# A change to a kernel

A Trainium2 kernel in raw Bass. Each change is traced through the code before it is run; then its result is given, and at the end why.

## The inputs

From the reference program:

~~~python
D_MODEL = 1024
BATCH = 1
SEQ = 256
DEPTH = 2
GRID_W = 64
WIN_H_MAX = 8
WIN_W = 16
COL_BLOCK = 16
COL_SLAB = 32
NA_HEADS = 8
NA_HEAD_DIM = 64
NA_WIDTH = NA_HEADS * NA_HEAD_DIM
GLA_HEADS = 4
GLA_DK = 64
GLA_DV = 128
GLA_QK_WIDTH = GLA_HEADS * GLA_DK
GLA_V_WIDTH = GLA_HEADS * GLA_DV
GLA_GATE_RANK = 16
GLA_TAU = 16.0
GLA_CHUNK = 64
MIX_WIDTH = NA_WIDTH + GLA_V_WIDTH
IN_SPLITS = (NA_WIDTH, NA_WIDTH, NA_WIDTH,
             GLA_QK_WIDTH, GLA_QK_WIDTH,
             GLA_V_WIDTH, GLA_V_WIDTH,
             GLA_GATE_RANK, GLA_GATE_RANK)
IN_WIDTH = sum(IN_SPLITS)
D_FF = 2816
EPS = 1e-6
NEG_INF = -1e30
D_MIX = D_MODEL
HEAD_DIM = 64
FOX_WIDTH = D_MIX // 4
DIL_WIDTH = D_MIX // 4
HGRN_WIDTH = D_MIX // 2
FOX_HEADS = FOX_WIDTH // HEAD_DIM
DIL_HEADS = DIL_WIDTH // HEAD_DIM
HGRN_EXPAND = 128
HGRN_HEADS = HGRN_WIDTH // HGRN_EXPAND
HGRN_VDIM = HGRN_WIDTH // HGRN_HEADS
HGRN_FDIM = HGRN_HEADS * HGRN_EXPAND
HGRN_CHUNK = 64
Q_BLOCK = 128
def setup_inputs(seed=0):
    out = dict(first_inputs(seed))
    for name, value in second_inputs(seed + 1).items():
        if name != "x":
            out[name + "_2"] = value
    return out
def setup_inputs(seed=0):
    import zlib
    import numpy as np
    out = dict(_drawn_inputs(seed))
    spreads = {}
    factors = {'ffn1_norm': 3.252,
     'na_gain': 2.78,
     'b_gate_f': 3.546,
     'b_gate_b': 3.711,
     'gla_gain': 5.325,
     'ffn2_norm': 5.462,
     'ffn1_norm_2': 4.959,
     'mix_norm_2': 3.894,
     'hgrn_lower_bounds_2': 33.114,
     'hgrn_out_norm_2': 27.297,
     'ffn2_norm_2': 5.774,
     'final_norm_2': 8.327}
    for name, (base, spread) in spreads.items():
        noise = np.random.default_rng([zlib.crc32(name.encode()), seed]).standard_normal(out[name].shape)
        drawn = base * np.exp(spread * noise) if base else spread * noise
        out[name] = jnp.asarray(drawn.astype(out[name].dtype))
    for name, factor in factors.items():
        out[name] = (out[name] * factor).astype(out[name].dtype)
    return out
~~~

## The kernel

This version passes the check below. Parts that the changes do not touch are left out, as marked.

~~~python
import numpy as np
import concourse.bass as bass
from concourse import mybir
from contextlib import ExitStack
F32 = mybir.dt.float32
F32R = mybir.dt.float32r
BF16 = mybir.dt.bfloat16
I32 = mybir.dt.int32
U8 = mybir.dt.uint8
ALU = mybir.AluOpType
ACT = mybir.ActivationFunctionType
AX = mybir.AxisListType
P = 128
T = 256
D = 1024
KC = D // P
FF = 2816
GROUPS = FF // 256
LAYERS = 2
UNIT = 2048
# ... lines 21 to 26 left out
MIX = [MIX1, MIX2]
TOKEN_MAJOR = {"gv0", "gv1", "nv0", "nv1", "hi0", "hi1", "fv", "dv"}
STEPS = ["diag", 32, 16, 8, 4, 2, 1, 64, 128]
MASKED = [32, 16, 8, 4, 2, 1, 64]
SPAN_AFTER = [{i + 3: i for i in range(9)}, {i + 4: i for i in range(9)}]
# ... lines 32 to 39 stand in the diff
def col_source(b, name):
    if b == 0:
        base = {"nq": 0, "nk": 512, "nv": 1024, "gq": 1536, "gk": 1792, "gv": 2048, "gr": 2560}
    else:
        base = {"fq": 0, "fk": 256, "fv": 512, "dq": 772, "dk": 1028, "dv": 1284,
# ... lines 45 to 47 left out
OUT_PAIRS = [2, 3, 0, 1]
def build(nc, stream0, stream1, stream2, xt, params, final_gain, code_w, gate_w, forget_w, rpb,
          lower, positions, forget_bias, c_square, c_level, c_col, c_att, c_freq, c_sel, c_reset, out):
    ctx = ExitStack()
    with ctx:
        def sb(name, shape, dt=F32):
            return ctx.enter_context(nc.sbuf_tensor(name, shape, dt))
        def sem(name):
            return ctx.enter_context(nc.semaphore(name))
# ... lines 57 to 62 left out
        h_hi = sb("h_hi", [P, KC, T], F32R)
        h_lo = sb("h_lo", [P, KC, T], F32R)
        scratch = sb("scratch", [P, 2, 512])
        act_hi = sb("act_hi", [P, 2, T], F32R)
        act_lo = sb("act_lo", [P, 2, T], F32R)
        rs = sb("rs", [P, T])
        square = sb("square", [P, 2, P])
        ident, ones = square[:, 0, :], square[:, 1, :]
# ... lines 71 to 76 left out
        par = sb("par", [P, PN])
# ... lines 78 to 90 left out
        def part(at, *shape):
            n = 1
            for k in shape:
                n *= k
            names = "abcd"[:len(shape)]
            view = arena[:, at:at + n]
            if len(shape) == 1:
                return view
            return view.rearrange(f"p ({' '.join(names)}) -> p {' '.join(names)}",
# ... lines 100 to 105 stand in the diff
        dec = part(6144, 4, T)
        decay_A = part(7168, 2, 4, T)
        pT = part(9216, 2, 512)
        codes, cw = part(9216, T), part(9216 + T, KC, 32)
        qk1, qks1 = part(10240, 2, 2, T), part(11264, 2, 2, T)
        qk2, qks2 = part(10240, 2, 4, T), part(12288, 2, 4, T)
        gw = part(12288, 512)
# ... lines 113 to 116 left out
        fc = part(15360, 2, T)[0:4]
        sel = sb("sel", [4, 4])
        bank = [ctx.enter_context(nc.psum_tensor(f"bank{i}", [P, 512], F32)) for i in range(8)]
        PB, PD, PX = bank[0:2], bank[2:6], bank[6:8]
        consts_loaded, x_loaded, small_loaded, bias_loaded = sem("consts_loaded"), sem("x_loaded"), sem("small_loaded"), sem("bias_loaded")
        mask2_loaded = sem("mask2_loaded")
        raw_ready = [sem(f"raw_ready{s}") for s in range(3)]
# ... lines 124 to 130 stand in the diff
        evicted = sem("evicted")
        code_ready, code_copied, z_ready, z_copied = sem("code_ready"), sem("code_copied"), sem("z_ready"), sem("z_copied")
        logit_ready, softplus_ready = sem("logit_ready"), sem("softplus_ready")
        d_ready, e_ready, qks_ready, span_ready, span_copied = sem("d_ready"), sem("e_ready"), sem("qks_ready"), sem("span_ready"), sem("span_copied")
        o_ready, o_sq, o_ms, o_rs = sem("o_ready"), sem("o_sq"), sem("o_ms"), sem("o_rs")
        mix_ready, mixhi_ready, mixlo_ready = sem("mix_ready"), sem("mixhi_ready"), sem("mixlo_ready")
        score_ready, max_ready, exp_ready, p_ready = sem("score_ready"), sem("max_ready"), sem("exp_ready"), sem("p_ready")
        pt_ready, pt_copied, head_ready, head_copied = sem("pt_ready"), sem("pt_copied"), sem("head_ready"), sem("head_copied")
        nsq, nms, nrs = sem("nsq"), sem("nms"), sem("nrs")
        rot_ready, rot_done, lb_step, ang_ready, trig_ready = sem("rot_ready"), sem("rot_done"), sem("lb_step"), sem("ang_ready"), sem("trig_ready")
        const_set, stored, bias_masked = sem("const_set"), sem("stored"), sem("bias_masked")
        layer_par = sem("layer_par")
        gsilu, rg_done = sem("gsilu"), sem("rg_done")
        heads_done = sem("heads_done")
        span_seen, load_issued = sem("span_seen"), sem("load_issued")
        forget_ready, sig_ready = sem("forget_ready"), sem("sig_ready")
        def use(b, L, s, off):
            return b * LAYERS * SLOT_USES[0][s] + L * SLOT_USES[b][s] + off
# ... lines 149 to 156 stand in the diff
            return 6 * b + 3 * L + j
        def unit_no(b, L, i):
            return b * LAYERS * len(MIX1) + L * len(MIX[b]) + i
        def ffn_no(b, L, j, g):
# ... lines 161 to 166 stand in the diff
            def load(s, n):
                place, unit = sp.snap(n % RAW), sp.snap(n)
                sp.wait_ge(lo_done[s], n + 1)
                sp.sem_inc(load_issued, 1)
                sp.wait_ge(raw_ready[s], 16 * n + 16)
                sp.sem_inc(load_issued, 1)
# ... lines 173 to 185 stand in the diff
                    for i in range(len(MIX[b]) + UNITS_OUT):
                        load(*mix_use(b, L, i))
                    ffn(b, L, 1)
            sp.wait_ge(x_ready, 4 * 14 + 4)
            sp.dma_start(out, x[:, :, :]).then_inc(stored, 16)
            sp.wait_ge(stored, 16)
# ... lines 192 to 236 left out
        def _(pe):
            mm = nc.tensor.matmul
            def ready(s, n):
                pe.wait_ge(lo_done[s], n + RAW + 1)
            def column_unit(dst, s, token_major, first_norm=None):
                hi, lo = w_hi[s], w_lo[s]
                for c in range(2):
                    for k in range(KC):
                        if first_norm is not None and c == 0 and k % 2 == 0:
                            pe.wait_ge(hlo_ready, 4 * first_norm + k // 2 + 1)
                        o = dst[:, c * T:(c + 1) * T]
                        if token_major:
                            tok = slice(c * P, (c + 1) * P)
                            w = slice(k * 256, (k + 1) * 256)
                            trio = [(h_hi[:, k, tok], hi[:, w]), (h_hi[:, k, tok], lo[:, w]), (h_lo[:, k, tok], hi[:, w])]
                        else:
                            w = slice(k * 256 + c * P, k * 256 + (c + 1) * P)
                            trio = [(hi[:, w], h_hi[:, k, :]), (hi[:, w], h_lo[:, k, :]), (lo[:, w], h_hi[:, k, :])]
                        for j, (a, r) in enumerate(trio):
                            last = mm(o, a, r, start=(k == 0 and j == 0), stop=(k == KC - 1 and j == 2))
                return last
            def row_unit(s, chunks_hi, chunks_lo, final=False):
                for k in range(2):
                    for c in range(KC):
                        w = slice(k * D + c * P, k * D + (c + 1) * P)
                        o = PD[c // 2][:, (c % 2) * T:(c % 2 + 1) * T]
                        for j, (a, r) in enumerate(((w_hi[s], chunks_hi[:, k, :]), (w_hi[s], chunks_lo[:, k, :]), (w_lo[s], chunks_hi[:, k, :]))):
                            last = mm(o, a[:, w], r, start=False, stop=final and k == 1 and j == 2 and c % 2 == 1)
                return last
# ... lines 266 to 299 stand in the diff
                pe.wait_ge(qks_ready, base + 1)
                if t >= 1:
                    pe.wait_ge(span_copied, base)
                src = (qk1, qk2)[b] if kind == "diag" else (qks1, qks2)[b]
                for j in range(2):
                    if b == 1 and kind == 128 and j == 1:
                        continue
                    for hd in range(4):
# ... lines 308 to 311 left out
                        tt = 1 - j if kind == 128 else j
                        o, at = (hd % 2, 2 * j + hd // 2) if b == 0 else (j, hd)
                        last = mm(PD[o][:, at * P:(at + 1) * P], src[rows, 1, ch, j * P:(j + 1) * P],
                                  src[rows, 0, ch, tt * P:(tt + 1) * P], start=True, stop=True)
                last.then_inc(span_ready, 1)
            def recurrence_out(b, L):
                pe.wait_ge(span_copied, len(STEPS) * (layer_no(b, L) + 1))
                for hd in range(4):
# ... lines 320 to 322 left out
                    if b == 0:
                        mm(o[:, at:at + T], v0, decay_A[:, 0, hd, :], start=True, stop=False)
                        last = mm(o[:, at:at + T], v1, decay_A[:, 1, hd, :], start=False, stop=True)
                    else:
                        mm(o[:, at:at + P], v0, decay_A[:, 0, hd, 0:P], start=True, stop=True)
                        mm(o[:, at + P:at + T], v0, decay_A[:, 0, hd, P:T], start=True, stop=False)
                        last = mm(o[:, at + P:at + T], v1, decay_A[:, 1, hd, P:T], start=False, stop=True)
                last.then_inc(o_ready, 1)
            def recurrence_norm(b, L):
                pe.wait_ge(max_ready, 8 * layer_no(b, L) + 8)
                pe.wait_ge(o_sq, layer_no(b, L) + 1)
                for i in range(2):
                    last = mm(PX[i][:, :], ones, dec[:, 2 * i:2 * i + 2, :], start=True, stop=True)
                last.then_inc(o_ms, 1)
            def scores(b, L, i):
# ... lines 338 to 346 left out
                for e in range(2):
# ... lines 348 to 350 left out
                    last = mm(o[:, 0:T], aq[rows, hp, q], ak[rows, hp, :], start=True, stop=not fox)
                    if fox:
                        hd = 2 * hp + e
                        mm(o[:, 0:T], sel[:, hd:hd + 1].to_broadcast((4, P)), fc[:, 1, :], start=False, stop=False)
                        last = mm(o[:, 0:T], fc[:, 0, q], sel[:, hd:hd + 1].to_broadcast((4, T)), start=False, stop=True)
                last.then_inc(score_ready, 1)
            def transposes(b, L, i):
# ... lines 358 to 361 left out
                for n in range(4):
                    last = nc.tensor.transpose(PD[2][:, n * P:(n + 1) * P], scratch[:, i % 2, n * P:(n + 1) * P], ident)
                last.then_inc(pt_ready, 1)
            def heads(b, L, i):
# ... lines 366 to 370 left out
                for e in range(2):
                    for kt in range(2):
                        last = mm(PD[3][64 * e:64 * e + 64, 0:P], av[:, kt, hp * P + 64 * e:hp * P + 64 * e + 64],
                                  pT[:, i % 2, (2 * e + kt) * P:(2 * e + kt + 1) * P], start=(kt == 0), stop=(kt == 1))
                last.then_inc(head_ready, 1)
            def mixing(b, L):
                nn = norm_no(b, L, 1)
                mean_square(nn)
# ... lines 379 to 385 stand in the diff
                for i, name in enumerate(MIX[b]):
                    s, n = mix_use(b, L, i)
                    ready(s, n)
                    if i >= 2:
                        pe.wait_ge(evicted, unit_no(b, L, i) - 1)
                    column_unit(PB[i % 2], s, name in TOKEN_MAJOR, split_no(b, L, 1) if i == 0 else None).then_inc(used[s], 1)
                    if b == 0 and i == 0:
                        pe.wait_ge(code_copied, L + 1)
                        for c in range(4):
                            last = mm(PD[c // 2][:, (c % 2) * T:(c % 2 + 1) * T], gw[0:32, c * P:(c + 1) * P], codes[0:32, :],
                                      start=True, stop=True)
                        last.then_inc(z_ready, 1)
# ... lines 398 to 408 left out
                    elif b == 1 and i == ROTATE_AFTER:
                        transposes(b, L, 2)
                        pe.wait_ge(max_ready, 8 * layer_no(b, L) + 3)
# ... lines 412 to 424 left out
                if b == 0:
                    pe.wait_ge(nsq, L + 1)
                    for c in range(4):
                        last = mm(PX[0][:, 0:T], ones, dec[:, c, :], start=(c == 0), stop=(c == 3))
                    last.then_inc(nms, 1)
                for i, pair in enumerate(OUT_PAIRS):
                    pe.wait_ge(mixlo_ready, 4 * layer_no(b, L) + i + 1)
# ... lines 432 to 435 left out
                    row_unit(s, h_hi[:, 2 * pair:2 * pair + 2, :], h_lo[:, 2 * pair:2 * pair + 2, :], final=i == 3).then_inc(used[s], 1)
            for s in range(3):
                pe.sem_inc(used[s], 1)
            pe.wait_ge(const_set, 2)
            pe.wait_ge(consts_loaded, 16 * N_CONSTS)
            for b in range(2):
# ... lines 442 to 445 left out
                mean_square(norm_no(b, LAYERS, 0))
        @block.scalar
        def _(act):
            fn = nc.scalar.activation
            def split(s, n):
# ... lines 451 to 465 stand in the diff
                act.drain()
# ... lines 467 to 490 stand in the diff
                name = MIX[b][i]
                slot, n = mix_use(b, L, i)
                act.wait_ge(used[slot], n + 2)
                src = PB[i % 2][:, :]
                kind, half = name[:2], int(name[2]) if len(name) > 2 else 0
                two = src.rearrange("p (c t) -> p c t", c=2)
                pair, cols = slice(2 * half, 2 * half + 2), slice(256 * half, 256 * half + 256)
                scale = 0.125 if kind in ("nq", "gq", "fq", "dq") else 1.0
                if kind == "nq":
                    for c in range(2):
                        dst = aq[:, 2 * half + c, :]
                        rev = bass.AP(tensor=dst.tensor, offset=dst.offset + 63, ap=[dst.ap[0], [64, 4], [-1, 64]])
                        ins = fn(rev, src[:, c * T:(c + 1) * T].rearrange("p (r c) -> p r c", c=64), ACT.Copy, scale=scale)
                    ins.then_inc(evicted, 1)
# ... lines 505 to 507 left out
                if kind == "hg":
                    fn(rg[:, pair, :], two, ACT.Exp, scale=-1.0).then_inc(evicted, 1)
# ... lines 510 to 515 left out
                fn(dst, two, ACT.Copy, scale=scale).then_inc(evicted, 1)
# ... lines 517 to 521 left out
            def softplus(t, z, no):
# ... lines 523 to 527 left out
                fn(t, t, ACT.Ln, bias=1.0).then_inc(softplus_ready, 1)
            def span_exp(b, L, t):
                act.wait_ge(d_ready, (len(STEPS) - 1) * layer_no(b, L) + t)
                fn(dec[:, :, :], dec[:, :, :], ACT.Exp, scale=(1 / 16, 1.0)[b]).then_inc(e_ready, 1)
            def recurrence_squares(b, L):
                act.wait_ge(o_ready, layer_no(b, L) + 1)
                for i in range(2):
                    ins = fn(dec[:, 2 * i:2 * i + 2, :].rearrange("p a b -> p (a b)"), PD[i][:, :], ACT.Square)
                ins.then_inc(o_sq, 1)
            def recurrence_rs(b, L):
                act.wait_ge(o_ms, layer_no(b, L) + 1)
                for i in range(2):
                    fn(cum[:, 2 * i:2 * i + 2, :].rearrange("p a b -> p (a b)"), PX[i][:, :], ACT.Ln, bias=eps[:, :], scale=1.0 / P)
                act.drain()
                fn(cum[:, :, :], cum[:, :, :], ACT.Exp, scale=-0.5).then_inc(o_rs, 1)
            def mixing(b, L):
# ... lines 544 to 552 stand in the diff
                else:
                    softplus(scratch[0:4, 0, 0:T], fc[:, 0, :], LAYERS + 2 * L)
                def softmax(i):
                    no = 8 * lno + i
                    act.wait_ge(max_ready, no + 1)
                    for e in range(2):
                        fn(scratch[:, i % 2, e * T:(e + 1) * T], scratch[:, i % 2, e * T:(e + 1) * T], ACT.Exp,
                           bias=stat[:, i % 2, e:e + 1], accum_out=stat[:, i % 2, 2 + e:3 + e])
                    act.drain().then_inc(exp_ready, 1)
                def copy_pt(i):
# ... lines 563 to 566 left out
                    fn(pT[:, i % 2, :], PD[2][:, :], ACT.Copy).then_inc(pt_copied, 1)
                def copy_head(i):
# ... lines 569 to 572 left out
                    if b == 0:
                        rev = bass.AP(tensor=dst.tensor, offset=dst.offset + 63, ap=[dst.ap[0], [64, 2], [-1, 64]])
                        fn(rev, PD[3][:, 0:P].rearrange("p (r c) -> p r c", c=64), ACT.Copy).then_inc(head_copied, 1)
                    else:
                        fn(dst, PD[3][:, 0:P], ACT.Copy).then_inc(head_copied, 1)
                def split_mixed(k):
                    act.wait_ge(mix_ready, 4 * lno + k + 1)
                    pair = OUT_PAIRS[k]
# ... lines 581 to 587 stand in the diff
                        softplus(dec[:, :, :], qk2[:, 1, :, :], LAYERS + 2 * L + 1)
                        act.wait_ge(gsilu, L + 1)
                        fn(qk2[:, 1, :, :], qk2[:, 1, :, :], ACT.Exp)
                        fn(qks2[:, 0, :, :], qks2[:, 0, :, :], ACT.Exp)
                        act.drain()
                        fn(qks2[:, 0, :, :], qks2[:, 0, :, :], ACT.Ln, bias=1.0).then_inc(rg_done, 1)
# ... lines 594 to 622 left out
                    split_mixed(k)
                if b == 0:
                    act.drain()
                    fn(dec[:, :, :], h[:, 0:4, :], ACT.Square).then_inc(nsq, 1)
                    act.wait_ge(nms, L + 1)
# ... lines 628 to 634 stand in the diff
            act.wait_ge(lb_step, 1)
            fn(lbt[:, 0:2, :], lbt[:, 0:2, :], ACT.Exp).then_inc(lb_step, 1)
            act.wait_ge(lb_step, 3)
            fn(lb_all[:, :, 0, :], lb_all[:, :, 0, :], ACT.Ln, scale=2.0 ** 40)
            fn(lb_all[:, :, 1, :], lb_all[:, :, 2, :], ACT.Ln).then_inc(lb_step, 1)
# ... lines 640 to 646 left out
        def _(dve):
            v = nc.vector
            tt, ts, stt = v.tensor_tensor, v.tensor_scalar, v.scalar_tensor_tensor
            def wide(ap, *shape):
                return ap.to_broadcast(shape)
            def split(s, n):
# ... lines 653 to 660 stand in the diff
                    ins = stt(h[:, k, :], x[:, k, :], gain(col, k), rs[:, :], ALU.mult, ALU.mult)
                    if k % 2:
                        ins.then_inc(h_ready, 1)
                for k in range(4):
                    dve.wait_ge(hhi_ready, 4 * sn + k + 1)
                    two = slice(2 * k, 2 * k + 2)
                    tt(h_lo[:, two, :], h[:, two, :], h_hi[:, two, :].bitcast(F32), ALU.subtract).then_inc(hlo_ready, 1)
            def update(s, n, scale):
                dve.wait_ge(used[s], n + 2)
                for k in range(4):
                    two = x[:, 2 * k:2 * k + 2, :].rearrange("p a b -> p (a b)")
# ... lines 672 to 705 stand in the diff
            def less(dst, a, r):
                shape = tuple(dst.shape)
                a = a if tuple(a.shape) == shape else wide(a, *shape)
                r = r if tuple(r.shape) == shape else wide(r, *shape)
                return tt(dst, a, r, ALU.subtract)
            def chunk(ap, c):
                return ap[:, :, 64 * c:64 * c + 64]
            def span_decay(b, L, t):
# ... lines 714 to 717 left out
                if m <= 32:
# ... lines 719 to 721 left out
                    ins = less(halves(fk, m)[0], ref, lo)
                    if b == 0:
                        lo, up = halves(bx, m)
                        ref = up[:, :, 0:1]
                        less(halves(fq, m)[0], ref, lo)
                        ins = less(halves(fk, m)[1], up, ref)
                elif m == 64:
                    for a in range(2):
                        v.tensor_copy(chunk(fq, 2 * a + 1), chunk(fx, 2 * a + 1))
                        ins = less(chunk(fk, 2 * a), ft[:, :, 2 * a:2 * a + 1], chunk(fx, 2 * a))
                        if b == 0:
                            less(chunk(fq, 2 * a), bt[:, :, 2 * a:2 * a + 1], chunk(bx, 2 * a))
                            ins = v.tensor_copy(chunk(fk, 2 * a + 1), chunk(bx, 2 * a + 1))
                else:
                    def add(dst, a, r):
# ... lines 737 to 822 left out
            def hgrn_gates(L):
# ... lines 824 to 835 left out
                tt(mn, mn, mx, ALU.subtract).then_inc(gsilu, 1)
# ... lines 837 to 842 left out
            def recurrence_out(b, L):
                lno = layer_no(b, L)
# ... lines 845 to 850 left out
                dve.wait_ge(o_rs, lno + 1)
# ... lines 852 to 855 left out
                for k in range(2):
                    tt(h[:, 4 + 2 * k:6 + 2 * k, :], h[:, 4 + 2 * k:6 + 2 * k, :], rg[:, 2 * k:2 * k + 2, :], ALU.mult)\
                        .then_inc(mix_ready, 1)
            def mixed_lo(lno, k):
                dve.wait_ge(mixhi_ready, 4 * lno + k + 1)
                two = slice(2 * OUT_PAIRS[k], 2 * OUT_PAIRS[k] + 2)
                tt(h_lo[:, two, :], h[:, two, :], h_hi[:, two, :].bitcast(F32), ALU.subtract).then_inc(mixlo_ready, 1)
# ... lines 863 to 871 stand in the diff
                        y, t = (aq, ak)[i][:, 2:4, :], scratch[:, 1, :].rearrange("p (c t) -> p c t", c=2)
                        tt(t, PX[i][:, :].rearrange("p (c t) -> p c t", c=2), wide(cos_sin[:, 1:2, :], P, 2, T), ALU.mult)
                        tt(y, y, wide(cos_sin[:, 0:1, :], P, 2, T), ALU.mult)
                        dve.drain()
                        tt(y, y, t, ALU.add).then_inc(rot_done, 1)
                        dve.drain()
                def masked(i):
# ... lines 879 to 893 left out
                    ts(stat[:, i % 2, 0:2], stat[:, i % 2, 4:6], -1.0, None, ALU.mult).then_inc(max_ready, 1)
                def normalise(i):
                    no = 8 * lno + i
                    dve.wait_ge(exp_ready, no + 1)
                    v.reciprocal(stat[:, i % 2, 2:4], stat[:, i % 2, 2:4])
                    dve.drain()
                    for e in range(2):
                        sc = scratch[:, i % 2, e * T:(e + 1) * T]
                        ins = ts(sc, sc, stat[:, i % 2, 2 + e:3 + e], None, ALU.mult)
                    ins.then_inc(p_ready, 1)
# ... lines 904 to 910 stand in the diff
                        hgrn_gates(L)
                    if b == 1 and i == 3:
                        dve.wait_ge(sig_ready, 2 * L + 3)
                        tt(qk2[:, 0, :, :], qk2[:, 0, :, :], sig_tmp[1], ALU.mult)
# ... lines 915 to 945 left out
                if b == 0:
                    dve.wait_ge(nrs, L + 1)
                    for k in range(2):
                        for c in range(2 * k, 2 * k + 2):
                            ins = stt(h[:, c, :], h[:, c, :], gain("ogain", c), rs[:, :], ALU.mult, ALU.mult)
                        ins.then_inc(mix_ready, 1)
                else:
                    dve.wait_ge(head_copied, 8 * lno + 8)
                    dve.sem_inc(mix_ready, 2)
# ... lines 955 to 961 stand in the diff
                dve.sem_inc(raw_ready[s], 16)
            dve.sem_inc(a_ready, 1)
            dve.sem_inc(heads_done, 1)
            dve.wait_ge(consts_loaded, 16 * N_CONSTS)
            v.tensor_copy(level[:, :, :, :].rearrange("p a b c -> p (a b c)"), part(0, 2 * len(MASKED) * P).bitcast(I32))
            posf, ang, turns = scratch[:, 0, T:2 * T], scratch[:, 1, 0:T], scratch[:, 1, T:2 * T]
# ... lines 968 to 986 left out
            for i, a in enumerate((posf, ang)):
                ins = ts(cos_sin[:, i, :], a, PI_IN, -PI_IN, ALU.min, ALU.max)
# ... lines 989 to 991 left out
            tt(lbt[:, 0:2, :], lb[:, :, :], wide(lbt[:, 2:3, :], P, 2, 4), ALU.subtract).then_inc(lb_step, 1)
# ... lines 993 to 1007 left out
            ts(lb_all[:, :, 0, :], lb[:, :, :], 1e-30, None, ALU.max).then_inc(lb_step, 1)
# ... lines 1009 to 1012 left out
            dve.sem_inc(x_ready, 4)
            for b in range(2):
                with dve.Fori(0, LAYERS) as L:
                    v.tensor_copy(par[:, :], par_all[:, bass.ds(layer_no(b, L), 1), :].rearrange("p a n -> p (a n)"))
# ... lines 1017 to 1023 stand in the diff
                nn = norm_no(b, LAYERS, 0)
                dve.wait_ge(rs_ready, nn + 1)
                for k in range(KC):
                    ins = stt(x[:, k, :], x[:, k, :], fgain[:, b, k:k + 1], rs[:, :], ALU.mult, ALU.mult)
                    if k % 2:
                        ins.then_inc(x_ready, 1)
# ... lines 1030 to 1033 left out
PI_IN = float(np.nextafter(np.float32(np.pi), np.float32(0)))
# ... lines 1035 to 1075 left out
def column_layout(w, c, n=256):
    return w[:, c:c + n].reshape(KC, P, n).transpose(1, 0, 2)
def weight_streams(i):
    out = [[], [], []]
    names = [("ffn1_wg", "ffn1_wu", "ffn1_wd", "w_in", "w_out", "ffn2_wg", "ffn2_wu", "ffn2_wd"),
             ("ffn1_w_gate_2", "ffn1_w_up_2", "ffn1_w_down_2", "w_in_2", "w_out_2",
              "ffn2_w_gate_2", "ffn2_w_up_2", "ffn2_w_down_2")]
    for b in range(2):
# ... lines 1084 to 1094 stand in the diff
            for n, pair in enumerate(OUT_PAIRS):
                out[MIX_SLOTS[b][len(MIX[b]) + n]].append(w_out[L][256 * pair:256 * pair + 256].reshape(2, P, D).transpose(1, 0, 2).reshape(P, UNIT))
            ffn(g2, u2, d2)
    return [np.stack(o) for o in out]
def kernel(**inputs):
# ... lines 1100 to 1110 left out
        for L in range(LAYERS):
# ... lines 1112 to 1137 left out
~~~

## The check

Each version is built for the chip and then run in the instruction-level simulator with its race detector on. The run must end, and the outputs must be finite and agree with the reference within bounds. A version can fail by a data race, a semaphore race, a deadlock, NaN or inf, wrong values, a read of memory that it has not written, or a refusal by the build. The simulator fills memory that was never written with NaN and refuses most reads of bytes that still belong to an earlier tile.

## Change 1, to the kernel above

~~~diff
--- before.py
+++ after.py
@@ -32,8 +32,9 @@
 ITEM_AFTER = [{4: 0, 5: 1, 6: 2, 7: 3, 8: 4, 9: 5, 10: 6, 11: 7}, {6: 0, 7: 1, 8: 2, 10: 3, 11: 4, 12: 5, 13: 6}]
 ROTATE_AFTER = 9
 UNITS_OUT = 4
-FFN_USES = [GROUPS + 1, GROUPS, GROUPS - 1]
-MIX_SLOTS = [[(i + 1) % 3 for i in range(16)], [(i + 1) % 3 for i in range(17)] + [1]]
+FFN_USES = [GROUPS, GROUPS, GROUPS]
+MIX_SLOTS = [[(i + 1) % 3 for i in range(14)] + [1, 0], [(i + 1) % 3 for i in range(18)]]
+SPLIT_ORDER = [list(range(14)) + [15, 14], list(range(18))]
 SLOT_USES = [[2 * FFN_USES[s] + m.count(s) for s in range(3)] for m in MIX_SLOTS]
 PCOLS = {"ffn1": (0, 8), "mix": (8, 8), "ffn2": (16, 8), "ogain": (24, 4), "rgain": (28, 4), "bias": (32, 4)}
 PN = 36
@@ -100,6 +101,7 @@
                                   **{names[i]: shape[i] for i in range(1, len(shape))})
         aq, ak = part(0, 4, T), part(1024, 4, T)
         av = part(2048, 2, 512)
+        gate_e = part(0, 512)
         rv = part(3072, 2, 512)
         rg = part(4096, 4, T)
         cum = part(5120, 4, T)
@@ -124,7 +126,7 @@
         hi_done = [sem(f"hi_done{s}") for s in range(3)]
         lo_done = [sem(f"lo_done{s}") for s in range(3)]
         used = [sem(f"used{s}") for s in range(3)]
-        eg_ready = sem("eg_ready")
+        gate_ready, eg_ready = sem("gate_ready"), sem("eg_ready")
         a_ready, ahi_ready, alo_ready = sem("a_ready"), sem("ahi_ready"), sem("alo_ready")
         x_ready, sq_ready, ms_ready = sem("x_ready"), sem("sq_ready"), sem("ms_ready")
         rs_ready, h_ready, hhi_ready, hlo_ready = sem("rs_ready"), sem("h_ready"), sem("hhi_ready"), sem("hlo_ready")
@@ -149,8 +151,15 @@
         def mix_use(b, L, i):
             s = MIX_SLOTS[b][i]
             return s, use(b, L, s, FFN_USES[s] + MIX_SLOTS[b][:i].count(s))
-        def ffn_use(b, L, j, s, g):
-            return use(b, L, s, g + (SLOT_USES[b][s] - FFN_USES[s] if j else 0))
+        def ffn_use(b, L, j, kind, g):
+            first, last = isinstance(g, int) and g == 0, isinstance(g, int) and g == GROUPS - 1
+            if kind == "gate":
+                s, off = (1, 0) if first else (0, g - 1)
+            elif kind == "up":
+                s, off = (2, 0) if first else (1, g)
+            else:
+                s, off = (0, GROUPS - 1) if last else (2, g + 1)
+            return s, use(b, L, s, off + (SLOT_USES[b][s] - FFN_USES[s] if j else 0))
         def norm_no(b, L, j):
             return 7 * b + 3 * L + j
         def split_no(b, L, j):
@@ -161,6 +170,8 @@
             return (4 * b + 2 * L + j) * GROUPS + g
         def layer_no(b, L):
             return 2 * b + L
+        def gain(col, k):
+            return par[:, PCOLS[col][0] + k:PCOLS[col][0] + k + 1]
         block = ctx.enter_context(nc.Block())
         @block.sync
         def _(sp):
@@ -173,13 +184,16 @@
                 sp.dma_start(raw[s][:, bass.ds(place, 1), :], streams[s][bass.ds(unit, 1), :, :].rearrange("a p n -> p a n"))\
                     .then_inc(raw_ready[s], 16)
             def ffn(b, L, j):
-                for s in range(2):
-                    load(s, ffn_use(b, L, j, s, 0))
-                with sp.Fori(1, GROUPS) as g:
-                    for s in range(2):
-                        load(s, ffn_use(b, L, j, s, g))
-                    load(2, ffn_use(b, L, j, 2, g - 1))
-                load(0, ffn_use(b, L, j, 0, GROUPS))
+                def group(g):
+                    load(*ffn_use(b, L, j, "gate", g))
+                    load(*ffn_use(b, L, j, "up", g))
+                    load(*ffn_use(b, L, j, "down", g - 1))
+                load(*ffn_use(b, L, j, "gate", 0))
+                load(*ffn_use(b, L, j, "up", 0))
+                group(1)
+                with sp.Fori(2, GROUPS) as g:
+                    group(g)
+                load(*ffn_use(b, L, j, "down", GROUPS - 1))
             for b in range(2):
                 with sp.Fori(0, LAYERS) as L:
                     ffn(b, L, 0)
@@ -266,34 +280,41 @@
             def clear_accumulators():
                 for d in PD:
                     mm(d[:, :], zero[:, :], square[:, :, :].rearrange("p a b -> p (a b)").bitcast(BF16), start=True, stop=False)
-            def mean_square(nn):
+            def mean_square(nn, bank=PX[0]):
                 for k in range(KC):
                     if k % 2 == 0:
                         pe.wait_ge(sq_ready, 4 * nn + k // 2 + 1)
-                    last = mm(PX[0][:, 0:T], ones, h[:, k, :], start=(k == 0), stop=(k == KC - 1))
+                    last = mm(bank[:, 0:T], ones, h[:, k, :], start=(k == 0), stop=(k == KC - 1))
                 last.then_inc(ms_ready, 1)
             def ffn(b, L, j):
                 nn = norm_no(b, L, 2 * j)
-                mean_square(nn)
-                clear_accumulators()
-                n = ffn_use(b, L, j, 0, 0)
-                ready(0, n)
-                column_unit(PB[0], 0, False, split_no(b, L, 2 * j)).then_inc(used[0], 1)
-                ready(1, ffn_use(b, L, j, 1, 0))
-                column_unit(PB[1], 1, False).then_inc(used[1], 1)
-                def down(g, s=2, n=None, final=False):
-                    n = ffn_use(b, L, j, 2, g) if n is None else n
+                def up(banks, g):
+                    s, n = ffn_use(b, L, j, "up", g)
+                    ready(s, n)
+                    column_unit(banks[1], s, False).then_inc(used[s], 1)
+                def gate(banks, g, first_norm=None):
+                    s, n = ffn_use(b, L, j, "gate", g)
+                    ready(s, n)
+                    column_unit(banks[0], s, False, first_norm).then_inc(used[s], 1)
+                def down(g, final=False):
                     pe.wait_ge(alo_ready, ffn_no(b, L, j, g) + 1)
+                    s, n = ffn_use(b, L, j, "down", g)
                     ready(s, n)
                     row_unit(s, act_hi, act_lo, final).then_inc(used[s], 1)
-                with pe.Fori(1, GROUPS) as g:
+                gate(PX, 0, split_no(b, L, 2 * j))
+                mean_square(nn, PD[0])
+                up(PX, 0)
+                gate(PB, 1)
+                up(PB, 1)
+                pe.wait_ge(rs_ready, nn + 1)
+                clear_accumulators()
+                down(0)
+                with pe.Fori(2, GROUPS) as g:
                     pe.wait_ge(a_ready, ffn_no(b, L, j, g) + 1)
-                    ready(0, ffn_use(b, L, j, 0, g))
-                    column_unit(PB[0], 0, False).then_inc(used[0], 1)
-                    ready(1, ffn_use(b, L, j, 1, g))
-                    column_unit(PB[1], 1, False).then_inc(used[1], 1)
+                    gate(PB, g)
+                    up(PB, g)
                     down(g - 1)
-                down(GROUPS - 1, 0, ffn_use(b, L, j, 0, GROUPS), final=True)
+                down(GROUPS - 1, final=True)
             def span_step(b, L, t):
                 kind = STEPS[t]
                 base = len(STEPS) * layer_no(b, L) + t
@@ -379,7 +400,7 @@
                 width = (32, 4)[b]
                 w = (cw, fw)[b]
                 pe.wait_ge(small_loaded, 32 * (layer_no(b, L) + 1))
-                pe.wait_ge(h_ready, 4 * split_no(b, L, 1) + 4)
+                pe.wait_ge(h_ready, 4 * layer_no(b, L) + 4)
                 for k in range(KC):
                     last = mm(PX[1][0:width, 0:T], w[:, k, :], h[:, k, :], start=(k == 0), stop=(k == KC - 1))
                 last.then_inc(code_ready, 1)
@@ -451,15 +472,15 @@
                 act.wait_ge(raw_ready[s], 16 * n + 32)
                 act.wait_ge(used[s], n + 1)
                 fn(w_hi[s][:, :], raw[s][:, bass.ds(n % RAW, 1), :].rearrange("p a n -> p (a n)"), ACT.Copy).then_inc(hi_done[s], 1)
-            def norm(nn, sn=None):
+            def norm(nn, mixing_no=None):
                 for k in range(4):
                     act.wait_ge(x_ready, 4 * nn + k + 1)
                     fn(h[:, 2 * k:2 * k + 2, :], x[:, 2 * k:2 * k + 2, :], ACT.Square).then_inc(sq_ready, 1)
                 act.wait_ge(ms_ready, nn + 1)
                 rsqrt(rs[:, :], PX[0][:, 0:T], 1.0 / D).then_inc(rs_ready, 1)
-                if sn is not None:
+                if mixing_no is not None:
                     for k in range(4):
-                        act.wait_ge(h_ready, 4 * sn + k + 1)
+                        act.wait_ge(h_ready, 4 * mixing_no + k + 1)
                         fn(h_hi[:, 2 * k:2 * k + 2, :], h[:, 2 * k:2 * k + 2, :], ACT.Copy).then_inc(hhi_ready, 1)
             def rsqrt(dst, src, scale):
                 fn(dst, src, ACT.Ln, bias=eps[:, :], scale=scale)
@@ -467,24 +488,40 @@
                 return fn(dst, dst, ACT.Exp, scale=-0.5)
             def ffn(b, L, j):
                 nn = norm_no(b, L, 2 * j)
-                for s in range(2):
-                    split(s, ffn_use(b, L, j, s, 0))
-                norm(nn, split_no(b, L, 2 * j))
+                if j == 0:
+                    split(*ffn_use(b, L, j, "gate", 0))
+                    act.wait_ge(layer_par, layer_no(b, L) + 1)
+                for k in range(4):
+                    act.wait_ge(x_ready, 4 * nn + k + 1)
+                    for c in range(2 * k, 2 * k + 2):
+                        ins = fn(h_hi[:, c, :], x[:, c, :], ACT.Copy, scale=gain(("ffn1", "ffn2")[j], c))
+                    ins.then_inc(hhi_ready, 1)
+                for k in range(4):
+                    fn(h[:, 2 * k:2 * k + 2, :], x[:, 2 * k:2 * k + 2, :], ACT.Square).then_inc(sq_ready, 1)
+                if j == 0:
+                    split(*ffn_use(b, L, j, "up", 0))
+                act.wait_ge(ms_ready, nn + 1)
+                rsqrt(rs[:, :], PD[0][:, 0:T], 1.0 / D).then_inc(rs_ready, 1)
                 def gate_exp(g):
-                    act.wait_ge(used[0], ffn_use(b, L, j, 0, g) + 2)
+                    act.wait_ge(gate_ready, ffn_no(b, L, j, g) + 1)
                     act.wait_ge(a_ready, ffn_no(b, L, j, g) + 1)
-                    fn(scratch[:, 0, :], PB[0][:, :], ACT.Exp, scale=-1.0).then_inc(eg_ready, 1)
+                    fn(gate_e, scratch[:, 0, :], ACT.Exp, scale=-1.0).then_inc(eg_ready, 1)
                 def gated_hi(g):
                     act.wait_ge(a_ready, ffn_no(b, L, j, g) + 2)
-                    act.wait_ge(used[2], ffn_use(b, L, j, 2, g) + 1)
+                    if not (isinstance(g, int) and g == 0):
+                        s, n = ffn_use(b, L, j, "down", g - 1)
+                        act.wait_ge(used[s], n + 2)
                     fn(act_hi[:, :, :].rearrange("p a b -> p (a b)"), scratch[:, 1, :], ACT.Copy).then_inc(ahi_ready, 1)
-                with act.Fori(1, GROUPS) as g:
-                    split(0, ffn_use(b, L, j, 0, g))
+                def group(g):
+                    split(*ffn_use(b, L, j, "gate", g))
                     gate_exp(g - 1)
-                    split(1, ffn_use(b, L, j, 1, g))
+                    split(*ffn_use(b, L, j, "up", g))
                     gated_hi(g - 1)
-                    split(2, ffn_use(b, L, j, 2, g - 1))
-                split(0, ffn_use(b, L, j, 0, GROUPS))
+                    split(*ffn_use(b, L, j, "down", g - 1))
+                group(1)
+                with act.Fori(2, GROUPS) as g:
+                    group(g)
+                split(*ffn_use(b, L, j, "down", GROUPS - 1))
                 gate_exp(GROUPS - 1)
                 gated_hi(GROUPS - 1)
             def evict(b, L, i):
@@ -544,9 +581,10 @@
                 lno = layer_no(b, L)
                 nn = norm_no(b, L, 1)
                 nunits = len(MIX[b])
-                for i in range(3):
+                for i in range(2):
                     split(*mix_use(b, L, i))
-                norm(nn, split_no(b, L, 1))
+                norm(nn, lno)
+                split(*mix_use(b, L, 2))
                 act.wait_ge(code_ready, lno + 1)
                 if b == 0:
                     fn(codes[0:32, :], PX[1][0:32, 0:T], ACT.Copy).then_inc(code_copied, 1)
@@ -581,7 +619,7 @@
                     fn(h_hi[:, 2 * pair:2 * pair + 2, :], h[:, 2 * pair:2 * pair + 2, :], ACT.Copy).then_inc(mixhi_ready, 1)
                 for i in range(nunits):
                     evict(b, L, i)
-                    split(*mix_use(b, L, i + 3))
+                    split(*mix_use(b, L, SPLIT_ORDER[b][i + 3]))
                     if b == 0 and i == 0:
                         softplus(qks1.rearrange("p a b t -> p (a b) t"), dec[:, :, :], L)
                     if b == 1 and i == 1:
@@ -628,7 +666,9 @@
                     rsqrt(rs[:, :], PX[0][:, 0:T], 1.0 / 512).then_inc(nrs, 1)
                 for k in range(2, 4):
                     split_mixed(k)
-                split(*mix_use(b, L, nunits + 3))
+                split(*mix_use(b, L, SPLIT_ORDER[b][nunits + 3]))
+                split(*ffn_use(b, L, 1, "up", 0))
+                split(*ffn_use(b, L, 1, "gate", 0))
             act.wait_ge(ang_ready, 1)
             fn(cos_sin[:, :, :], cos_sin[:, :, :], ACT.Sin).then_inc(trig_ready, 1)
             act.add_instruction(mybir.InstLoadActFuncSet(name=nc.get_next_instruction_name(), act_func_set_id=EXP_LN_SET, ins=[], outs=[]))
@@ -653,8 +693,6 @@
                 dve.wait_ge(hi_done[s], n + 1)
                 tt(w_lo[s][:, :], raw[s][:, bass.ds(n % RAW, 1), :].rearrange("p a n -> p (a n)"), w_hi[s][:, :].bitcast(F32),
                    ALU.subtract).then_inc(lo_done[s], 1)
-            def gain(col, k):
-                return par[:, PCOLS[col][0] + k:PCOLS[col][0] + k + 1]
             def norm(nn, sn, col):
                 dve.wait_ge(rs_ready, nn + 1)
                 for k in range(KC):
@@ -672,34 +710,58 @@
                     stt(two, PD[k][:, :], scale, two, ALU.mult, ALU.add).then_inc(x_ready, 1)
             def ffn(b, L, j):
                 nn = norm_no(b, L, 2 * j)
-                for s in range(2):
-                    split(s, ffn_use(b, L, j, s, 0))
-                norm(nn, split_no(b, L, 2 * j), ("ffn1", "ffn2")[j])
-                def gated(g):
+                if j == 0:
+                    split(*ffn_use(b, L, j, "gate", 0))
+                for k in range(4):
+                    dve.wait_ge(hhi_ready, 4 * split_no(b, L, 2 * j) + k + 1)
+                    for c in range(2 * k, 2 * k + 2):
+                        ins = stt(h_lo[:, c, :], x[:, c, :], gain(("ffn1", "ffn2")[j], c), h_hi[:, c, :].bitcast(F32),
+                                  ALU.mult, ALU.subtract)
+                    ins.then_inc(hlo_ready, 1)
+                if j == 0:
+                    split(*ffn_use(b, L, j, "up", 0))
+                def two(ap):
+                    return ap.rearrange("p (c t) -> p c t", c=2)
+                rs2 = wide(rs[:, None, :], P, 2, T)
+                def scaled_gate(banks, g):
+                    s, n = ffn_use(b, L, j, "gate", g)
+                    dve.wait_ge(used[s], n + 2)
+                    tt(two(scratch[:, 0, :]), two(banks[0][:, :]), rs2, ALU.mult).then_inc(gate_ready, 1)
+                def gated(banks, g):
                     dve.wait_ge(eg_ready, ffn_no(b, L, j, g) + 1)
-                    e = scratch[:, 0, :]
-                    ts(e, e, 1.0, None, ALU.add)
+                    ts(gate_e, gate_e, 1.0, None, ALU.add)
+                    tt(two(scratch[:, 0, :]), two(scratch[:, 0, :]), rs2, ALU.mult)
                     dve.drain()
-                    v.reciprocal(e, e)
+                    v.reciprocal(gate_e, gate_e)
                     dve.drain()
-                    tt(e, e, PB[0][:, :], ALU.mult)
+                    tt(gate_e, gate_e, scratch[:, 0, :], ALU.mult)
                     dve.drain()
-                    dve.wait_ge(used[1], ffn_use(b, L, j, 1, g) + 2)
-                    tt(scratch[:, 1, :], e, PB[1][:, :], ALU.mult).then_inc(a_ready, 1)
+                    s, n = ffn_use(b, L, j, "up", g)
+                    dve.wait_ge(used[s], n + 2)
+                    tt(scratch[:, 1, :], gate_e, banks[1][:, :], ALU.mult).then_inc(a_ready, 1)
                 def gated_lo(g):
                     dve.wait_ge(ahi_ready, ffn_no(b, L, j, g) + 1)
                     tt(act_lo[:, :, :].rearrange("p a b -> p (a b)"), scratch[:, 1, :],
                        act_hi[:, :, :].rearrange("p a b -> p (a b)").bitcast(F32), ALU.subtract).then_inc(alo_ready, 1)
-                with dve.Fori(1, GROUPS) as g:
-                    split(0, ffn_use(b, L, j, 0, g))
-                    gated(g - 1)
-                    split(1, ffn_use(b, L, j, 1, g))
+                def group(banks, g):
+                    scaled_gate(banks, g - 1)
+                    split(*ffn_use(b, L, j, "gate", g))
+                    gated(banks, g - 1)
+                    split(*ffn_use(b, L, j, "up", g))
                     gated_lo(g - 1)
-                    split(2, ffn_use(b, L, j, 2, g - 1))
-                split(0, ffn_use(b, L, j, 0, GROUPS))
-                gated(GROUPS - 1)
+                    split(*ffn_use(b, L, j, "down", g - 1))
+                dve.wait_ge(rs_ready, nn + 1)
+                group(PX, 1)
+                with dve.Fori(2, GROUPS) as g:
+                    group(PB, g)
+                scaled_gate(PB, GROUPS - 1)
+                split(*ffn_use(b, L, j, "down", GROUPS - 1))
+                gated(PB, GROUPS - 1)
                 gated_lo(GROUPS - 1)
-                update(0, ffn_use(b, L, j, 0, GROUPS), 0.5)
+                if j == 0:
+                    for i in range(2):
+                        split(*mix_use(b, L, i))
+                update(*ffn_use(b, L, j, "down", GROUPS - 1), 0.5)
             def halves(ap, m):
                 w = ap.rearrange("p c (n two m) -> p (c n) two m", two=2, m=m)
                 return w[:, :, 0, :], w[:, :, 1, :]
@@ -863,9 +925,8 @@
             def mixing(b, L):
                 lno = layer_no(b, L)
                 nunits = len(MIX[b])
-                for i in range(3):
-                    split(*mix_use(b, L, i))
                 norm(norm_no(b, L, 1), split_no(b, L, 1), "mix")
+                split(*mix_use(b, L, 2))
                 def rotate(L):
                     for i in range(2):
                         dve.wait_ge(rot_ready, 2 * L + i + 1)
@@ -904,7 +965,7 @@
                 if b == 1:
                     forget_sums(L)
                 for i in range(nunits):
-                    split(*mix_use(b, L, i + 3))
+                    split(*mix_use(b, L, SPLIT_ORDER[b][i + 3]))
                     if b == 0 and i == 0:
                         gates(b, L)
                     if b == 1 and i == 1:
@@ -955,7 +1016,9 @@
                 mixed_lo(lno, 2)
                 mixed_lo(lno, 3)
                 dve.drain().then_inc(heads_done, 1)
-                split(*mix_use(b, L, nunits + 3))
+                split(*mix_use(b, L, SPLIT_ORDER[b][nunits + 3]))
+                split(*ffn_use(b, L, 1, "up", 0))
+                split(*ffn_use(b, L, 1, "gate", 0))
                 update(*mix_use(b, L, nunits + 3), 1.0)
             for s in range(3):
                 dve.sem_inc(lo_done[s], RAW)
@@ -1017,7 +1080,7 @@
                     if b == 1:
                         v.tensor_copy(lbs[:, :, :].rearrange("p a b -> p (a b)"),
                                       lb_all[:, bass.ds(L, 1), :, :].rearrange("p a b c -> p (a b c)"))
-                    dve.drain()
+                    dve.drain().then_inc(layer_par, 1)
                     ffn(b, L, 0)
                     mixing(b, L)
                     ffn(b, L, 1)
@@ -1084,11 +1147,16 @@
         g1, u1, d1, w_in, w_out, g2, u2, d2 = (i[k] for k in names[b])
         for L in range(LAYERS):
             def ffn(g, u, d):
-                for n in range(GROUPS):
-                    out[0].append(column_layout(g[L], 256 * n).reshape(P, UNIT))
-                    out[1].append(column_layout(u[L], 256 * n).reshape(P, UNIT))
-                    out[2 if n < GROUPS - 1 else 0].append(
-                        d[L][256 * n:256 * n + 256].reshape(2, P, D).transpose(1, 0, 2).reshape(P, UNIT))
+                def gate_up(n, gate_slot, up_slot):
+                    out[gate_slot].append(column_layout(g[L], 256 * n).reshape(P, UNIT))
+                    out[up_slot].append(column_layout(u[L], 256 * n).reshape(P, UNIT))
+                def down(n, slot):
+                    out[slot].append(d[L][256 * n:256 * n + 256].reshape(2, P, D).transpose(1, 0, 2).reshape(P, UNIT))
+                gate_up(0, 1, 2)
+                for n in range(1, GROUPS):
+                    gate_up(n, 0, 1)
+                    down(n - 1, 2)
+                down(GROUPS - 1, 0)
             ffn(g1, u1, d1)
             for n, name in enumerate(MIX[b]):
                 out[MIX_SLOTS[b][n]].append(column_layout(w_in[L], col_source(b, name)).reshape(P, UNIT))
~~~

### Trace

1. The diff, in order.
 - Tables: `FFN_USES` becomes [11,11,11], the tails of `MIX_SLOTS` change, `SPLIT_ORDER` is new.
 - `gate_e = part(0, 512)` aliases the first half of `aq`. Semaphore `gate_ready` is new.
 - `ffn_use` now returns slot and use number. `gain` moves outward.
 - SP: loads follow the new slots, with group 1 peeled.
 - PE: group 0 goes to `PX`, the mean square goes to `PD[0]`, and the clear follows `rs_ready`.
 - PE mixing: the `h_ready` count changes.
 - ACT: `h_hi` is built from `x` times gain, squares go to `h`, `gate_exp` reads scratch, and splits move.
 - DVE: `h_lo` comes from `x`, `scaled_gate` is new, and splits move before `update`.
 - DVE: `layer_par` is raised on the drain. Host: stream order changes.

2. Slot counts. Gate 0 is slot 1 use 0, and gates 1..10 are slot 0 uses 0..9. Up 0 is slot 2 use 0, and ups 1..10 are slot 1 uses 1..10. Downs 0..9 are slot 2 uses 1..10, and down 10 is slot 0 use 10. That is 11 per slot. The host appends gate 0 to stream 1, up 0 to 2, then gate n to 0, up n to 1, down n-1 to 2, and finally down 10 to 0. The positions agree.

3. Mixing slots. Block 0 is 1,2,0,...,1,2,1,0, so units 12..15 use slots 1,2,1,0. The slot totals are 5,6,5. `mix_use` offsets start at 11, and the second FFN starts at 11+count. Block 1 has 18 units, six per slot. The host indexes the same `MIX_SLOTS`, so counts and data stay aligned.

4. Can `SPLIT_ORDER` deadlock? In block 0, trip i=11 splits unit 15 (slot 0, after unit 11). The tail splits unit 14 (slot 1, after unit 12), then up 0 (slot 2, after 13), then gate 0 (slot 1, after 14). PE runs 12,13,14,15. Unit 14's weights come before gate 0 in both ACT and DVE order, and gate 0 waits `used[1]` for unit 14. PE reaches unit 14 with `mixlo_ready` from `mixed_lo(lno, 2)`, issued earlier. In block 1, unit 17 follows 14 in slot 0, up 0 follows 16, and gate 0 follows 15; all complete without the later splits. No cycle.

5. Can SP block, since its load order differs from the split order? A load waits for an older split of its own slot and, on `raw_ready`, for the earlier load of that slot. `RAW`'s value is left out; even at 1, load 14 waits for split 12 and load 15 for split 11, both ahead of the reordered pair. Gate 0 then waits at most for split 14, and up 0 for split 13. None of these splits needs a later load. No reader of `load_issued` is printed.

6. FFN head. ACT waits `x_ready, 4 * nn + k + 1` and writes `h_hi`. Its earlier PE readers ended before `update` passed its `used` wait. DVE waits `hhi_ready` at 4*split_no+k+1, then writes `x*gain - h_hi` into `h_lo`. Each FFN still adds four counts, so `split_no` (three per layer) holds. `h_ready` rises only in mixing, matching `4 * lno`.

7. Who writes `par` before ACT reads it? DVE copies, drains and raises `layer_par`; ACT waits `layer_no + 1`. For the second FFN the same copy stands. Could the next layer's copy overtake ACT's read? DVE waited all four `hhi_ready` counts of that FFN first. The scale is a [P,1] SBUF operand in fp32; the Trainium skill's ScalarE page allows a per-partition pointer scale. Closed.

8. The banks. Gate 0 writes `PX[0]` after `hlo_ready`, which follows every earlier DVE and ACT use of it (`rs_ready` at the final norm, `nrs` in block 0 mixing). `mean_square(nn, PD[0])` waits `sq_ready`; ACT issues squares only after all four `x_ready` waits, so the previous `update` has read every PD bank. ACT reads `PD[0]` and raises `rs_ready`. PE has `pe.wait_ge(rs_ready, nn + 1)` before `clear_accumulators()`. The clear's `start=True` therefore cannot collide or destroy the sum.

9. First group. DVE waits `rs_ready`, then `used[1]` for gate 0, and writes `scratch[:, 0]`. Then it splits gate 1, which lets PE run `gate(PB, 1)`. ACT split gate 1 before `gate_exp(0)`. ACT waits `gate_ready` and writes `gate_e`. DVE `gated(PX, 0)` waits `eg_ready` and up 0; then up 1 splits. `gated_lo(0)` raises `alo_ready`, down 0 is split after up 0's slot is free, and PE runs `down(0)`. All progress.

10. Middle trip g=5. PE waits gated(4) through `a_ready` = ffn_no(5)+1, counting the initial 1, so both PB banks are read out. Gate 5's split follows `scaled_gate(4)`, and up 5's follows `gated(4)`; neither needs PE's trip 5. `gated_hi(4)` waits for down(3), slot 2 offset 4, done in trip 4. Expression indices run 1..9, and `gated_hi(1)` asks for down 0 as slot 2 offset 1. The integer-only special cases are never missed.

11. Last trip. ACT splits down 10 into slot 0 after gate 10 is used. DVE does `scaled_gate(10)`, that split, then `gated(10)`. `gated_hi(10)` waits down 9. Mix splits 0 and 1 take slots 1 and 2 after up 10 and down 9. `update` waits slot 0. No circular wait.

12. Arithmetic. Scratch holds G·rs, `gate_e` is exp(-G·rs), and scratch is multiplied by `rs` again. Is the second `rs` an error? Up in `banks[1]` is unscaled U, so the product is sigmoid(G·rs)·G·rs·rs·U, which is silu(G·rs)·(U·rs). Correct.

13. Hazards in scratch and `gate_e`. DVE rewrites scratch 0 only after `eg_ready`, when ACT has finished reading. Drains separate the add, reciprocal and product. ACT rewrites `gate_e` after `a_ready` of the previous group, which follows DVE's last read. Scratch 1 is protected by `ahi_ready`. After an FFN `rs` is rewritten only after `x_ready` of its `update`, later than all the FFN's DVE uses.

14. Does `gate_e` hit live arena data? `aq` belongs to attention. Its PE reads end before the mixing `update`, and its next evictions follow the next `x_ready`. The startup `level` copy reads from arena 0 on DVE and precedes `gate_ready`. Left-out DMA lines might target this range; the printed ones do not show it.

15. Broadcast `rs[:, None, :]` to [P,2,T] has a zero step in the middle dimension, like the broadcast of `cos_sin[:, 1:2, :]`. Each multiply reads at most one PSUM tensor, as VectorE requires. Both SBUF and PSUM operands start at partition 0. No tensor is added to SBUF, since `gate_e` is a view.

16. Forecast: a pass. The riskiest new access is the norm sum in `PD[0]`, closed by `pe.wait_ge(rs_ready, nn + 1)` before the clear. Residual doubt is the left-out arena traffic and load bookkeeping; a data race there would be the likeliest failure.

Verdict before the run: it passes the check (chance of passing: 84 in 100).

### Result

The version passed the check.

## Why change 1 passed

A near version failed with a data race:

~~~text
RaceCondition: Single-core race (core 0)
WRITE(par) without proper synchronization with prior op READ(par) which is Activation instruction #6, but this WRITE is only synchronized with Activation instructions through #4.
Prior Instruction I-6060 : ACT Activation wait:S[x_ready]>=R[Activation_tmp_6057] out=[dt.float32r@h_hi_set:[[2048, 128], [1, 256]]] in=[dt.float32@x_set:[[2048, 128], [1, 256]], 0, dt.float32@par_set:[[36, 128], [1, 1]], 0] func=ActivationFunctionType.Copy 
Current Instruction I-7654 : DVE TensorCopy out=[dt.float32@par_set:[[36, 128], [1, 36]]] in=[dt.float32@par_all_set:R[DVE_tmp_7659][[144, 128], [1, 36]]] 
~~~

From that version to this one (the hunks that bear on the fault; 5 others are left out):

~~~diff
--- before.py
+++ after.py
@@ -490,4 +491,5 @@
                 if j == 0:
                     split(*ffn_use(b, L, j, "gate", 0))
+                    act.wait_ge(layer_par, layer_no(b, L) + 1)
                 for k in range(4):
                     act.wait_ge(x_ready, 4 * nn + k + 1)
@@ -1079,5 +1081,5 @@
                         v.tensor_copy(lbs[:, :, :].rearrange("p a b -> p (a b)"),
                                       lb_all[:, bass.ds(L, 1), :, :].rearrange("p a b c -> p (a b c)"))
-                    dve.drain()
+                    dve.drain().then_inc(layer_par, 1)
                     ffn(b, L, 0)
                     mixing(b, L)
~~~

The change adds a read of `par` on ACT, beside DVE's own: `fn(h_hi[:, c, :], x[:, c, :], ACT.Copy, scale=gain(...))`. Before it, DVE both copied `par` and used the printed FFN gain, so its queue and `dve.drain()` kept them apart.

`x_ready` cannot order the new reader. At start `dve.sem_inc(x_ready, 4)` precedes the first `v.tensor_copy(par[:, :], ...)`, and at a later layer `update`, or the final-norm multiply before block 1, raises it before that layer's copy. This version closes the gap with `dve.drain().then_inc(layer_par, 1)` and `act.wait_ge(layer_par, layer_no(b, L) + 1)`. In the other direction DVE waits for all four `hhi_ready` counts, so the next copy follows ACT's reads. For j = 1 no copy intervenes.

The near version lacks both lines. Its message pairs the ACT Activation reading `par_set`, waiting only on `x_ready`, with the DVE TensorCopy writing `par_set`: the read came first and nothing ordered the write after it. The rule, stated by the skill's architecture page, is that engines are ordered only through semaphores; the message reports that such an ordering is missing. Five other hunks differ too and are not printed; the message names only the read and the write of `par`, and what those hunks do alone is not run.

The trace in hindsight. Step 7 decided it: it asks who writes `par` before ACT reads it and names `layer_par`, then closes the reverse order with `hhi_ready`. Step 16 instead ranks the norm sum in `PD[0]` as riskiest; the near version broke on `par`.

One step is false. Step 10 says "Expression indices run 1..9": inside `Fori(2, GROUPS)` gate and up also receive g = 2..10, so they reach 10. Its conclusion stands, since only down has a special case at 10 and it is passed as an integer there.

Steps 5 and 14 rest on left-out lines: `RAW` and the arena DMAs. The pass settles those doubts for the simulator, not for the chip.

To carry over. When a per-layer parameter read moves to another engine, check that the reader waits on a semaphore raised after the copy, and that the next copy waits for the reader; a data semaphore raised before the copy does not order it.
